# A change to a kernel

A Trainium2 kernel in Tile for eight cores. Each change is traced through the code before it is run; then its result is given, and at the end why.

## The inputs

From the reference program:

~~~python
D_MODEL = 1024
BATCH = 1
SEQ = 2048
DEPTH = 1
MEM_LEN = 256
CHUNK = 64
EPS = 1e-6
MLSTM_HEADS = 4
MLSTM_W = D_MODEL // 2
MLSTM_HD = MLSTM_W // MLSTM_HEADS
CONV_W = 4
F_BIAS_LO = 3.0
F_BIAS_HI = 6.0
GLA_HEADS = 4
GLA_WV = D_MODEL // 2
GLA_WK = GLA_WV // 2
GLA_DK = GLA_WK // GLA_HEADS
GLA_DV = GLA_WV // GLA_HEADS
GLA_RANK = 16
GLA_TAU = 16.0
XATTN_HEADS = 4
XATTN_HD = D_MODEL // XATTN_HEADS
D_FF = 4 * D_MODEL
IN_SPLITS = [MLSTM_W, MLSTM_W, MLSTM_W, MLSTM_W, MLSTM_HEADS, MLSTM_HEADS,
             GLA_WK, GLA_WK, GLA_WV, GLA_WV, GLA_RANK]
D_IN = sum(IN_SPLITS)
IN_SPLIT_IDX = [int(c) for c in np.cumsum(IN_SPLITS)[:-1]]
MIX_W = MLSTM_W + GLA_WV
kernel_name = 'hybrid_mlstm_gla_block'
_drawn_inputs = setup_float32
def setup_float32(seed: int = 0) -> dict:
    key = jax.random.key(0)
    ks = jax.random.split(key, 24)
    f32 = jnp.float32
    def nrm(k, shape, scale):
        return jax.random.normal(k, shape, f32) * scale
    def gain(k, shape):
        return 1.0 + 0.01 * jax.random.normal(k, shape, f32)
    f_bias = (jnp.linspace(F_BIAS_LO, F_BIAS_HI, MLSTM_HEADS, dtype=f32)[None]
              + nrm(ks[6], (DEPTH, MLSTM_HEADS), 0.01))
    return {
        'x': nrm(ks[0], (BATCH, SEQ, D_MODEL), 1.0),
        'mem': nrm(ks[1], (BATCH, MEM_LEN, D_MODEL), 1.0),
        'mix_norm_g': gain(ks[2], (DEPTH, D_MODEL)),
        'w_in': nrm(ks[3], (DEPTH, D_MODEL, D_IN), D_MODEL ** -0.5),
        'conv_w': nrm(ks[4], (DEPTH, CONV_W, 2 * MLSTM_W), CONV_W ** -0.5),
        'conv_b': nrm(ks[5], (DEPTH, 2 * MLSTM_W), 0.01),
        'mlstm_i_b': nrm(ks[7], (DEPTH, MLSTM_HEADS), 0.1),
        'mlstm_f_b': f_bias,
        'mlstm_norm_g': gain(ks[8], (DEPTH, MLSTM_W)),
        'gla_wa2': nrm(ks[9], (DEPTH, GLA_RANK, GLA_WK), GLA_RANK ** -0.5),
        'gla_ba': nrm(ks[10], (DEPTH, GLA_WK), 0.1),
        'gla_norm_g': gain(ks[11], (DEPTH, GLA_WV)),
        'w_out': nrm(ks[12], (DEPTH, MIX_W, D_MODEL), MIX_W ** -0.5),
        'xattn_norm_g': gain(ks[13], (DEPTH, D_MODEL)),
        'mem_norm_g': gain(ks[14], (DEPTH, D_MODEL)),
        'wq_x': nrm(ks[15], (DEPTH, D_MODEL, D_MODEL), D_MODEL ** -0.5),
        'wk_x': nrm(ks[16], (DEPTH, D_MODEL, D_MODEL), D_MODEL ** -0.5),
        'wv_x': nrm(ks[17], (DEPTH, D_MODEL, D_MODEL), D_MODEL ** -0.5),
        'wo_x': nrm(ks[18], (DEPTH, D_MODEL, D_MODEL), D_MODEL ** -0.5),
        'mlp_norm_g': gain(ks[19], (DEPTH, D_MODEL)),
        'w1': nrm(ks[20], (DEPTH, D_MODEL, D_FF), D_MODEL ** -0.5),
        'w2': nrm(ks[21], (DEPTH, D_FF, D_MODEL), D_FF ** -0.5),
        'final_norm_g': gain(ks[22], (D_MODEL,)),
    }
def setup_float32(seed=0):
    import zlib
    import numpy as np
    out = dict(_drawn_inputs(seed))
    spreads = {}
    factors = {'mix_norm_g': 5.368,
     'conv_b': 64.0,
     'mlstm_i_b': 64.0,
     'mlstm_norm_g': 200.0,
     'gla_ba': 3.067,
     'gla_norm_g': 35.018,
     'xattn_norm_g': 23.447,
     'mem_norm_g': 24.349,
     'mlp_norm_g': 177.225,
     'final_norm_g': 178.351}
    for name, (base, spread) in spreads.items():
        noise = np.random.default_rng([zlib.crc32(name.encode()), seed]).standard_normal(out[name].shape)
        drawn = base * np.exp(spread * noise) if base else spread * noise
        out[name] = __import__('jax').numpy.asarray(drawn.astype(out[name].dtype))
    for name, factor in factors.items():
        out[name] = (out[name] * factor).astype(out[name].dtype)
    return out
def setup_inputs():
    return {k: jnp.asarray(v).astype(jnp.bfloat16) for k, v in setup_float32(0).items()}
~~~

## The kernel

This version passes the check below. Parts that the changes do not touch are left out, as marked.

~~~python
import math
from concourse import mybir
import concourse.bass as bass
from concourse.libnrt import PhysicalAddress
from concourse.replica_groups import logical_to_physical_core_id
from concourse.kernels.custom_comms.operand import get_peer_info
A = mybir.AluOpType
AF = mybir.ActivationFunctionType
AX = mybir.AxisListType
BF = mybir.dt.bfloat16
F32 = mybir.dt.float32
H16 = mybir.dt.float16
LN16 = math.log(16.0)
EPS = 1e-6
NEG = -1.0e30
LNC = math.log(0.25 * 128 ** -0.5)
PE = mybir.EngineType.PE
PL = mybir.EngineType.Pool
CORE = ("core_a", "core_b", "hbm")
def input_shard_spec():
    return {
        "x": (None, CORE, None),
        "wk_x": (None, None, CORE),
        "wv_x": (None, None, CORE),
    }
def kernel(tc, ins, outs):
    nc = tc.nc
    out = outs[0]
    G = [list(range(8))]
# ... lines 30 to 33 left out
    with tc.sbuf_pool(name="cst", bufs=1) as cst, \
            tc.sbuf_pool(name="wp", bufs=1) as wp, \
            tc.psum_pool(name="ps", bufs=1) as ps:
        def mm_bank(name):
            return ps.tile([128, 512], F32, name=name, tag="mm", bufs=4)
        def tp_bank(name):
            return ps.tile([128, 8, 128], H16, name=name, tag="tp", bufs=2)
        def sm_bank(name):
            return ps.tile([128, 512], F32, name=name, tag="sm", bufs=2)
        mx_cm = tc.sbuf_pool(name="mix", bufs=1)
        mx_ = mx_cm.__enter__()
        wk = mx_
        DV, AC = mybir.EngineType.DVE, mybir.EngineType.Activation
        ms0 = tc.manual_schedule(engines={PE, PL, DV, AC})
        ms0.__enter__()
        xt = cst.tile([128, 2, 1024], BF, name="xt")
        for t in range(2):
            nc.sync.dma_start(out=xt[:, t, :], in_=x[t * 128:(t + 1) * 128, :])
        vec = cst.tile([50, 128], BF, name="vec")
        vec2 = cst.tile([32, 128], BF, name="vec2")
        voff = {}
        rows = [0, 0]
        def vload(which, key, ap, n):
            row = rows[which]
            (nc.sync, nc.gpsimd)[which].dma_start(out=(vec, vec2)[which][row:row + n, :], in_=ap)
            voff[key] = row + 50 * which
            rows[which] += n
# ... lines 61 to 64 left out
        W_ga = mx_.tile([128, 8, 16], BF, name="w_ga")
        W_if = mx_.tile([128, 8, 8], BF, name="w_if")
# ... lines 67 to 69 left out
        half = cst.tile([128, 16], F32, name="half")
        nc.vector.memset(half[:], -0.5)
        epsc = cst.tile([128, 1], F32, name="epsc")
        nc.vector.memset(epsc[:], EPS)
        ident = cst.tile([128, 128], BF, name="ident")
# ... lines 75 to 77 left out
        identh = cst.tile([128, 128], H16, name="identh")
        nc.vector.tensor_copy(identh[:], ident[:])
        ifb = mx_.tile([4, 2], BF, name="ifb")
        nc.gpsimd.dma_start(out=ifb[:, 0:1], in_=ins["mlstm_i_b"].rearrange("o h -> h o"))
        nc.gpsimd.dma_start(out=ifb[:, 1:2], in_=ins["mlstm_f_b"].rearrange("o h -> h o"))
        wa2 = mx_.tile([16, 256], BF, name="wa2")
        nc.gpsimd.dma_start(out=wa2[:], in_=ins["gla_wa2"][0])
        LV = cst.tile([128, 8, 2, 256], H16, name="LV", tag="x1")
        gW = mx_.tile([128, 8, 80], BF, name="gW")
        nc.vector.memset(gW[:], 0.0)
        Rt = mx_.tile([128, 256], F32, name="Rt")
        nc.vector.memset(Rt[:], 0.0)
        vA = mx_.tile([128, 2, 4, 129], H16, name="vA")
        nc.vector.memset(vA[:, :, :, 128:129], 1.0)
        Sb = mx_.tile([128, 2, 256], H16, name="Sb")
        nc.vector.memset(Sb[:], 0.0)
        RING = 9
        def chunk(name, pieces, shape=None, t=None):
            if t is None:
                t = wp.tile([128, 8, 512], BF, name=name, tag="ring", bufs=RING)
            v = t if shape is None else t[:].rearrange("p a b -> p (a b)")[:, 0:shape[0] * shape[1]].rearrange(
                "p (a b) -> p a b", a=shape[0])
            for (dst, src) in pieces:
                nc.sync.dma_start(out=v[:, dst[0]:dst[1], :], in_=src)
            return v
        def colchunk(name, w, c0, n, parts=4, t=None):
            step = 8 // parts
            return chunk(name, [((i * step, (i + 1) * step),
                                 w[i * step * 128:(i + 1) * step * 128, c0:c0 + n].rearrange("(k p) c -> p k c", p=128))
                                for i in range(parts)], shape=(8, n), t=t)
# ... lines 108 to 115 left out
        memkv = wp.tile([128, 8, 512], BF, name="memkv", tag="ring", bufs=RING)
# ... lines 117 to 122 left out
        fg = cst.tile([128, 1024], BF, name="fg")
# ... lines 124 to 128 left out
        vT = cst.tile([128, 84], F32, name="vT")
        vTb = cst.tile([128, 84], BF, name="vTb")
        def vecT(src, c0, n):
            vps = ps.tile([128, 8, 128], BF, name=f"vps{c0}", tag="tp", bufs=2)
            nc.tensor.transpose(vps[:, 0, 0:n], src[0:n, :], ident[0:n, 0:n])
            nc.vector.tensor_copy(vT[:, c0:c0 + n], vps[:, 0, 0:n])
            nc.vector.tensor_copy(vTb[:, c0:c0 + n], vT[:, c0:c0 + n])
        def vcol(key, i=0):
            return vT[:, voff[key] + i:voff[key] + i + 1]
        def rstd_of(ss, n, scale, name, P=128):
            r = wk.tile([P, n], F32, name=name)
            nc.vector.tensor_scalar(out=r[:], in0=ss, scalar1=scale, scalar2=EPS, op0=A.mult, op1=A.add)
            nc.gpsimd.tensor_tensor(out=r[:], in0=r[:], in1=half[0:P, 0:n], op=A.pow)
            return r
        junk = cst.tile([128, 1024], H16, name="junk")
        def tr_evac(xs, dst, gkey, name, P=128, ks=range(8), nd=5, idt=None, dt=H16, tag="tp", split=True):
            ks = list(ks)
            bufs = {"tp": 2, "mm": 4}[tag]
            ta = ps.tile([128, 8, 128], dt, name=name + "_tp", tag=tag, bufs=bufs)
            tb = ps.tile([128, 8, 128], dt, name=name + "_tq", tag=tag, bufs=bufs) if split else ta
# ... lines 149 to 160 left out
        def norm_r(src, name, P=128):
            ss = wk.tile([P, 1], F32, name=name + "_ss")
            nc.scalar.activation(junk[0:P, :], src, AF.Square, accum_out=ss[:])
            r = wk.tile([P, 1], F32, name=name + "_r")
            nc.scalar.activation(r[:], ss[:], AF.Ln, scale=1.0 / 1024, bias=epsc[0:P, :])
            nc.scalar.activation(r[:], r[:], AF.Exp, scale=-0.5)
            return r
        def rms2(sp, name):
            r = wk.tile([128, 1], F32, name=name)
            nc.vector.tensor_scalar(out=r[:], in0=sp[:, 0:1], scalar1=1.0 / 1024, scalar2=EPS, op0=A.mult, op1=A.add)
            nc.scalar.activation(r[:], sp[:, 1:2], AF.Ln, scale=1.0 / 1024, bias=r[:])
            nc.scalar.activation(r[:], r[:], AF.Exp, scale=-0.5)
            return r
        def norm_ss(src, name):
            ss = wk.tile([128, 1], F32, name=name + "_ss")
            nc.scalar.activation(junk[:], src, AF.Square, scale=1.0 / 32, accum_out=ss[:])
            return ss
        def norm_sc(src, r, name, P=128):
            xs = wk.tile([P, 1024], H16, name=name + "_xs", tag="xs3" if P == 3 else "xs128", bufs=1 if P == 3 else 2)
            nc.vector.tensor_scalar(out=xs[:], in0=src, scalar1=r[:, 0:1], scalar2=None, op0=A.mult)
            return xs
        def norm_xs(src, name, P=128, sq_dve=False, early=False):
            ss = wk.tile([P, 1], F32, name=name + "_ss")
            xs = wk.tile([P, 1024], H16, name=name + "_xs", tag="xs3" if P == 3 else "xs128", bufs=1 if P == 3 else 2)
# ... lines 185 to 189 left out
            if early:
                r = wk.tile([P, 1], F32, name=name + "_r")
# ... lines 192 to 199 left out
        hT = mx_.tile([128, 8, 260], H16, name="hT", tag="t4c")
        def warm(n):
            for i in range(n):
                nc.tensor.matmul(wu[:, 0:128], lhsT=ident[:], rhs=ident[:], start=True, stop=True)
        ifbf = mx_.tile([4, 2], F32, name="ifbf")
        rr = []
        for t in range(2):
            sp = wk.tile([128, 2], F32, name=f"xnss{t}")
# ... lines 208 to 220 left out
        dgc = mx_.tile([128, 8, 3, 128], H16, name="dgc", tag="dg")
# ... lines 222 to 226 left out
        identf = cst.tile([128, 128], F32, name="identf")
        nc.vector.tensor_copy(identf[:], ident[:])
        ones4 = mx_.tile([4, 128], F32, name="ones4")
        nc.vector.memset(ones4[:], 1.0)
        hx = mx_.tile([128, 8, 3], H16, name="hx")
        nc.vector.tensor_copy(hx[:], hT[:, :, 257:260])
        ms0.__exit__(None, None, None)
        EXK = cst.tile([128, 8, 512], H16, name="EXK")
        EXS = mx_.tile([128, 8, 772], H16, name="EXS")
        EXA = mx_.tile([128, 8, 10], F32, name="EXA")
        HX = mx_.tile([128, 8, 24], H16, name="HX")
        with tc.collective(replica_groups=G, shared_outs=[EXK[:], EXS[:], EXA[:], HX[:]], sems=4) as cc:
# ... lines 239 to 253 left out
            mask01 = mx_.tile([128, 384], H16, name="mask01")
# ... lines 255 to 258 left out
            seg = mx_.tile([128, 48], F32, name="seg")
# ... lines 260 to 262 left out
            def conv_mm(W, h, ci, name):
                u = mm_bank(name + "_u")
                for k in range(8):
                    nc.tensor.matmul(u[:, 0:259], lhsT=W[:, k, h * 128:(h + 1) * 128], rhs=hT[:, k, 1:260],
                                     start=(k == 0), stop=(k == 7))
                us = wk.tile([128, 260], H16, name=name + "_us", tag="cy", bufs=2)
                nc.scalar.copy(us[:, 0:259], u[:, 0:259])
                ub = wk.tile([128, 256], F32, name=name + "_ub", tag="cub", bufs=2)
                ubs[name] = nc.scalar.activation(ub[:], u[:, 3:259], AF.Identity, scale=vcol("cw", 24 + ci), bias=vcol("cb", ci))
                return us, ub
            def conv_out(uu, ci, dst, name):
                us, ub = uu
                y = sm_bank(name + "_y")
                for j in range(3):
                    nc.tensor.matmul(y[:, 0:256], lhsT=dgc[:, ci, j, :], rhs=us[:, j:j + 256], start=(j == 0), stop=(j == 2))
                nc.vector.tensor_tensor(out=ub[:], in0=ub[:], in1=y[:, 0:256], op=A.add)
                th = wk.tile([128, 256], F32, name=name + "_th", tag="cth", bufs=2)
                ta = nc.scalar.activation(th[:], ub[:], AF.Tanh, scale=0.5)
                return ta, nc.vector.scalar_tensor_tensor(out=dst, in0=th[:], scalar=1.0, in1=ub[:], op0=A.add,
                                                          op1=A.mult)
            def pair_proj(W, c0, dst, scale, name):
                u = mm_bank(name + "_u")
                for c in range(2):
                    for k in range(8):
                        nc.tensor.matmul(u[:, c * 256:(c + 1) * 256], lhsT=W[:, k, c0 + c * 128:c0 + (c + 1) * 128],
                                         rhs=hT[:, k, 4:260], start=(k == 0), stop=(k == 7))
                nc.scalar.activation(dst[:].rearrange("p c t -> p (c t)"), u[:], AF.Copy, scale=scale)
            def tok_proj(W, t, name, evac, mid=None):
                u = mm_bank(name)
                for k in range(8):
                    if mid is not None and k == 4:
                        mid()
                    nc.tensor.matmul(u[:], lhsT=hT[:, k, 4 + t * 128:132 + t * 128], rhs=W[:, k, :], start=(k == 0),
                                     stop=(k == 7))
                evac(u)
            kT = mx_.tile([128, 4, 256], H16, name="kT")
            qT = mx_.tile([128, 4, 256], H16, name="qT")
            gkT = mx_.tile([128, 2, 256], H16, name="gkT")
            gqT = mx_.tile([128, 2, 256], H16, name="gqT")
            gv = mx_.tile([128, 2, 512], H16, name="gv")
            def mv(t):
                tok_proj(W_mv, t, f"mv{t}", lambda u: nc.scalar.copy(
                    vA[:, t, :, 0:128], u[:].rearrange("p (h e) -> p h e", h=4)))
            def gvp(t):
                tok_proj(W_gv, t, f"gv{t}", lambda u: nc.scalar.copy(gv[:, t, :], u[:]))
            def ku(h):
                return conv_mm(W_mk, h, 4 + h, f"k{h}")
            def kd(h, us):
                return conv_out(us, 4 + h, kT[:, h, :], f"k{h}")
            def qu(h):
                return conv_mm(W_mq, h, h, f"q{h}")
            def qd_(h, us):
                return conv_out(us, h, qT[:, h, :], f"q{h}")
# ... lines 316 to 320 left out
            gaT = mx_.tile([16, 256], H16, name="gaT")
            ga_act = nc.scalar.copy(gaT[:], gps[64:80, 0:256])
            irow = mx_.tile([4, 256], F32, name="irow", tag="r4b")
            nc.vector.tensor_scalar(out=irow[:], in0=gps[0:4, 0:256], scalar1=ifbf[:, 0:1], scalar2=None, op0=A.add)
            zrow = mx_.tile([4, 256], F32, name="zrow", tag="r4a")
            zr_dve = nc.vector.tensor_scalar(out=zrow[:], in0=gps[32:36, 0:256], scalar1=ifbf[:, 1:2], scalar2=None, op0=A.add)
            onesg = mx_.tile([128, 256], F32, name="onesg")
            nc.vector.memset(onesg[:], 1.0)
            pid = nc.vector.partition_id()
            ptab = cst.tile([128, 16], F32, name="ptab")
            nc.vector.memset(ptab[:, 0:8], 1.0)
            nc.vector.memset(ptab[:, 8:16], 0.0)
            pm = cst.tile([128, 8], F32, name="pm")
# ... lines 334 to 340 left out
            def log_sigmoid(z, shape, name):
                az = wk.tile(shape, F32, name=name + "_a", **({"tag": "garg", "bufs": 2} if shape[0] == 128 else {}))
                nc.scalar.activation(az[:], z, AF.Abs)
                nc.scalar.activation(az[:], az[:], AF.Exp, scale=-1.0)
                lns.append(nc.scalar.activation(az[:], az[:], AF.Ln, bias=1.0))
                ls = az
                nc.vector.scalar_tensor_tensor(out=ls[:], in0=z, scalar=0.0, in1=az[:], op0=A.min, op1=A.subtract)
                return ls
            lf = log_sigmoid(zrow[:], [4, 256], "lf")
            zg = wk.tile([128, 512], F32, name="zg", tag="garg", bufs=2)
# ... lines 351 to 356 left out
            Frow = mx_.tile([4, 256], F32, name="Frow")
            nc.vector.tensor_tensor_scan(out=Frow[:], data0=onesg[0:4, :], data1=lf[:], initial=0.0, op0=A.mult, op1=A.add)
            nc.vector.tensor_tensor(out=Rt[0:4, :], in0=irow[:], in1=Frow[:], op=A.subtract)
            Arow = mx_.tile([4, 256], F32, name="Arow", tag="r4b")
            nc.vector.tensor_tensor_scan(out=Arow[:], data0=Rt[0:4, :], data1=Rt[0:4, :], initial=NEG, op0=A.max,
                                         op1=A.max)
            nAr = mx_.tile([4, 256], F32, name="nAr", tag="r4a")
            nc.vector.tensor_scalar(out=nAr[:], in0=Arow[:], scalar1=-1.0, scalar2=None, op0=A.mult)
            cc.wait_inc(semH, incH, acquire=[HX[:]])
            halo = nc.vector.tensor_scalar(out=hT[:, :, 1:4], in0=HX[:, ds((pid + 7) % 8, 1), :].rearrange(
                "p o (k s) -> p (o k) s", k=8), scalar1=pm[:, 0:1], scalar2=None, op0=A.mult)
            NB = mx_.tile([128, 4, 256], F32, name="NB", tag="NB")
            NB2 = mx_.tile([128, 4, 128], F32, name="NB2")
            nAd = nc.dram_tensor("nAd", [1, 4, 256], F32)
# ... lines 371 to 373 left out
            Bc = mx_.tile([128, 2, 256], F32, name="Bc")
# ... lines 375 to 380 left out
            fadiag = mx_.tile([4, 8], F32, name="fadiag")
# ... lines 382 to 387 left out
            cols = mx_.tile([128, 2, 96], F32, name="cols")
            for t in range(2):
                nc.tensor.transpose(cps[:, t * 96:(t + 1) * 96], Rt[0:96, t * 128:(t + 1) * 128], identf[0:96, 0:96])
            mine = mx_.tile([128, 772], H16, name="mine")
            minef = mx_.tile([128, 10], F32, name="minef")
            with tc.issue_after(halo.ins):
                nc.vector.tensor_copy(minef[:, 0:8], cps[:, 256:264])
                nc.vector.tensor_copy(cols[:].rearrange("p t c -> p (t c)"), cps[:, 0:192])
                wcol = mx_.tile([128, 2, 4], F32, name="wcol")
# ... lines 397 to 412 left out
            for half_ in (128, 64, 32):
                n = 128 // half_
                Bv = Bc[:].rearrange("p c (n two s) -> p (c n) two s", two=2, s=half_)
                arg = wk.tile([128, 2 * n, 2, half_], F32, name=f"ga{half_}", tag="garg", bufs=2)
# ... lines 417 to 419 left out
                E = wk.tile([128, 2 * n, 2, half_], H16, name=f"gE{half_}", tag=f"gE{half_}")
# ... lines 421 to 424 left out
            argd = wk.tile([128, 16, 32], F32, name="gad", tag="garg", bufs=2)
# ... lines 426 to 430 left out
            bl16 = mx_.tile([128, 2], F32, name="bl16")
            nc.vector.tensor_scalar(out=bl16[:], in0=minef[:, 8:10], scalar1=1.0 / 16, scalar2=None, op0=A.mult)
            kwT = wk.tile([128, 2, 256], H16, name="kwT", tag="kwT")
# ... lines 434 to 436 left out
            kw = wk.tile([128, 2, 2, 128], H16, name="kw", tag="xs3")
# ... lines 438 to 454 left out
            wks = mx_.tile([128, 2, 4, 128], H16, name="wks", tag="wks")
# ... lines 456 to 477 left out
            W_oq = [wp.tile([128, 8, 512], BF, name=n_, tag="ring", bufs=RING) for n_ in ("w_out0", "w_out1", "w_q0", "w_q1")]
# ... lines 479 to 486 left out
            for t in range(2):
                nc.gpsimd.tensor_scalar(out=mr[t][:], in0=mr[t][:], scalar1=EPS, scalar2=None, op0=A.add)
                nc.gpsimd.tensor_tensor(out=mr[t][:], in0=mr[t][:], in1=half[:, 0:1], op=A.pow)
            cc.wait_inc(semA, incA, acquire=[EXA[:]])
            with tc.issue_after(k2s.ins):
                sc = EXA
                dec = mx_.tile([128, 6, 8], F32, name="dec")
# ... lines 494 to 497 left out
                Pf = mx_.tile([128, 6, 8], F32, name="Pf")
# ... lines 499 to 501 left out
                Gs = mx_.tile([128, 6, 8], F32, name="Gs")
                nc.vector.tensor_tensor(out=Gs[:], in0=Pf[:, :, 7:8].to_broadcast([128, 6, 8]), in1=Pf[:], op=A.subtract)
                L = mx_.tile([128, 8, 4], F32, name="L")
                nc.vector.tensor_tensor(out=L[:], in0=sc[:, :, 0:4], in1=sc[:, :, 4:8], op=A.add)
                nc.vector.tensor_tensor(out=L[:], in0=L[:], in1=Gs[:, 0:4, :].rearrange("p n j -> p j n"), op=A.add)
                pneg = mx_.tile([128, 8], F32, name="pneg")
                nc.vector.tensor_scalar(out=pneg[:], in0=pm[:], scalar1=-1.0, scalar2=-NEG, op0=A.add, op1=A.mult)
                nc.vector.tensor_tensor(out=L[:], in0=L[:], in1=pneg[:].unsqueeze(2).to_broadcast([128, 8, 4]), op=A.add)
                m_in = mx_.tile([128, 4], F32, name="m_in")
                nc.vector.reduce_max(out=m_in[:], in_=L[:].rearrange("p j h -> p h j"), axis=AX.X)
                nc.vector.tensor_tensor(out=m_in[:], in0=m_in[:], in1=Pf[:, 0:4, 7], op=A.max)
                wj = mx_.tile([128, 8, 6], F32, name="wj")
# ... lines 514 to 520 left out
            ab = mx_.tile([128, 2, 3, 4], F32, name="ab")
            Ap = mx_.tile([128, 2, 4], F32, name="Ap")
# ... lines 523 to 533 left out
            dg = mx_.tile([128, 7, 6, 128], H16, name="dg", tag="dg")
# ... lines 535 to 546 left out
            Es = [wk.tile([128, 384], H16, name=f"E{h}", tag="E", bufs=4) for h in range(4)]
            def decay(h):
                nc.scalar.activation(Es[h][:, 0:256], NB[:, h, :], AF.Exp, bias=cols[:, 0, h:h + 1])
                nc.scalar.activation(Es[h][:, 256:384], NB2[:, h, :], AF.Exp, bias=cols[:, 1, h:h + 1])
# ... lines 551 to 553 left out
            tmo = mx_.tile([128, 2, 512], H16, name="tmo")
            ggr = mx_.tile([128, 2, 512], H16, name="ggr")
            def mo_evac(t, u):
                nc.scalar.activation(tmo[:, t, :], u[:], AF.Tanh, scale=0.5)
                nc.vector.tensor_scalar(out=tmo[:, t, :], in0=tmo[:, t, :], scalar1=1.0, scalar2=None, op0=A.add)
            def mo(t):
                tok_proj(W_mo, t, f"mo{t}", lambda u: mo_evac(t, u))
            tanh_last = []
            def gr_evac(t, u):
                th = wk.tile([128, 512], H16, name="grth", tag="grth", bufs=2)
                tanh_last.append(nc.scalar.activation(th[:], u[:], AF.Tanh, scale=0.5))
                nc.vector.scalar_tensor_tensor(out=ggr[:, t, :], in0=th[:], scalar=1.0, in1=u[:], op0=A.add, op1=A.mult)
            Ps = []
            def scoresT(h):
                sT = mm_bank(f"sT{h}")
                nc.tensor.matmul(sT[:, 0:256], lhsT=kT[:, h, 0:128], rhs=qT[:, h, 0:256], start=True, stop=True)
                nc.tensor.matmul(sT[:, 256:384], lhsT=kT[:, h, 128:256], rhs=qT[:, h, 128:256], start=True, stop=True)
                P = Es[h]
                nc.vector.scalar_tensor_tensor(out=P[:], in0=sT[:, 0:384], scalar=math.exp(LNC), in1=Es[h][:],
                                               op0=A.mult, op1=A.mult)
                Ps.append(P)
# ... lines 575 to 584 left out
            numl = mx_.tile([128, 2, 4, 129], F32, name="numl", tag="numl")
            for h in range(4):
                P = Ps[h]
# ... lines 588 to 595 left out
            with tc.issue_after(wjm.ins):
                for half_ in (128, 64, 32):
                    E = gargs[half_]
# ... lines 599 to 607 left out
            Eq = wk.tile([128, 16, 32], BF, name="Eq", tag="gE128")
            nc.scalar.activation(Eq[:], argd[:], AF.Exp, scale=1.0 / 16)
            Ek = wk.tile([128, 16, 32], BF, name="Ek", tag="gE64")
# ... lines 611 to 617 left out
            E0_ = wk.tile([128, 2, 256], H16, name="E0_", tag="gE32")
            nc.scalar.activation(E0_[:], Bc[:], AF.Exp, scale=1.0 / 16)
            q0 = mx_.tile([128, 2, 256], H16, name="q0")
            nc.vector.scalar_tensor_tensor(out=q0[:], in0=E0_[:], scalar=16.0, in1=gqT[:], op0=A.mult, op1=A.mult)
            def hs(tile_, h, a, b):
                p0 = (h % 2) * 64
                return tile_[p0:p0 + 64, h // 2, a:b]
            kw_ = dict(skip_group_check=True)
            PG = mx_.tile([128, 4, 384], H16, name="PG")
            def gla_scores(hp):
                hh = (2 * hp, 2 * hp + 1)
                ATs = {h: mm_bank(f"AT{h}") for h in hh}
                def mm(kt_, qt_, ka, kb, qa, qb, p0, c0, **flags):
                    for h in hh:
                        nc.tensor.matmul(ATs[h][p0:p0 + kb - ka, c0:c0 + qb - qa], lhsT=hs(kt_, h, ka, kb),
                                         rhs=hs(qt_, h, qa, qb), **flags, **kw_)
# ... lines 634 to 643 left out
                for i in range(8):
                    p0 = 32 * (i % 4)
                    mm(kd, qd, 32 * i, 32 * i + 32, 32 * i, 32 * i + 32, p0, p0 if i < 4 else 256 + p0, start=False,
                       stop=(i == 7))
                for h in hh:
                    nc.vector.tensor_tensor(out=PG[:, h, :], in0=ATs[h][:, 0:384], in1=mask01[:], op=A.mult)
            mT = mx_.tile([128, 8, 256], H16, name="mT", tag="t4a")
            mo(1)
            tok_proj(W_gr, 1, "gr1", lambda u: gr_evac(1, u), mid=lambda: gla_scores(0))
            tr_evac(mxs[0], mT[:, :, 0:128], "memg", "mn0", nd=4)
            gla_scores(1)
            mn_last = tr_evac(mxs[1], mT[:, :, 128:256], "memg", "mn1", nd=4)
            with tc.issue_after(mn_last.ins):
                nc.scalar.preload_act_table_set("natural_log_exp_and_others")
            cc.wait_inc(semS, incS, acquire=[EXS[:]])
            Cb = mx_.tile([128, 4, 129], H16, name="Cb")
            cb0 = sm_bank("cb0")
# ... lines 661 to 664 left out
            for (dst, b_, c0, n) in blk:
                for j in range(7):
                    nc.tensor.matmul(dst, lhsT=dg[:, j, b_, :], rhs=EXS[:, j, c0:c0 + n], start=(j == 0), stop=(j == 6))
            nc.vector.tensor_copy(Sb[0:64, :, 0:128], cb1[0:64, 0:256].rearrange("p (c e) -> p c e", c=2))
            nc.vector.tensor_copy(Sb[64:128, :, 128:256], cb1[64:128, 0:256].rearrange("p (c e) -> p c e", c=2))
            nc.scalar.copy(Cb[:, 0:3, :].rearrange("p h e -> p (h e)"), cb0[:, 0:387])
            nc.scalar.copy(Cb[:, 3, :], cb1[:, 256:385])
            x1 = cst.tile([128, 2, 1024], F32, name="x1", tag="x1")
            gm0 = voff["mng"]
            gmf = cst.tile([128, 8], F32, name="gmf")
            nc.vector.tensor_scalar(out=gmf[:], in0=vT[:, gm0:gm0 + 8], scalar1=0.5, scalar2=None, op0=A.mult)
            gmh = cst.tile([128, 8], BF, name="gmh")
            nc.vector.tensor_scalar(out=gmh[:], in0=vT[:, gm0:gm0 + 8], scalar1=0.5, scalar2=None, op0=A.mult)
            ys = []
            nums = wk.tile([128, 2, 4, 129], F32, name="nums", tag="NB")
            def ymm(t):
                y = wk.tile([128, 1024], H16, name=f"y{t}", tag="xs128", bufs=2)
                ys.append(y)
                og = mm_bank(f"og{t}")
                for h in range(4):
                    nc.tensor.matmul(og[:, h * 128:(h + 1) * 128], lhsT=PG[:, h, t * 128:(t + 1) * 128],
                                     rhs=gv[:, 0, h * 128:(h + 1) * 128], start=(h == 0), stop=False, **kw_)
                    if t == 1:
                        nc.tensor.matmul(og[:, h * 128:(h + 1) * 128], lhsT=PG[:, h, 256:384],
                                         rhs=gv[:, 1, h * 128:(h + 1) * 128], start=False, stop=False, **kw_)
                for c in range(2):
                    nc.tensor.matmul(og[:, c * 256:(c + 1) * 256], lhsT=q0[:, c, t * 128:(t + 1) * 128],
                                     rhs=Sb[:, c, :], start=False, stop=(c == 1), **kw_)
                ibs = []
                for hp in range(2):
                    ib = sm_bank(f"ib{t}{hp}")
                    ibs.append(ib)
                    for h2 in range(2):
                        h = hp * 2 + h2
                        nc.tensor.matmul(ib[:, h2 * 129:(h2 + 1) * 129], lhsT=qT[:, h, t * 128:(t + 1) * 128],
                                         rhs=Cb[:, h, :], start=True, stop=True)
                return y, og, ibs
            yst = {}
            def yel_a(t, y, og, ibs):
                num = nums[:, t]
                ss = wk.tile([128, 8], F32, name=f"hss{t}")
                rs = wk.tile([128, 8], F32, name=f"hr{t}")
                yst[t] = (ss, rs)
                for h in range(4):
                    nc.scalar.activation(junk[:, 128:256], og[:, h * 128:(h + 1) * 128], AF.Square,
                                         accum_out=ss[:, 4 + h:5 + h])
                nc.scalar.activation(rs[:, 4:8], ss[:, 4:8], AF.Ln, scale=1.0 / 128, bias=epsc[:])
                nc.scalar.activation(rs[:, 4:8], rs[:, 4:8], AF.Exp, scale=-0.5)
                for h in range(4):
                    nc.vector.scalar_tensor_tensor(out=num[:, h, :], in0=ibs[h // 2][:, h % 2 * 129:(h % 2 + 1) * 129],
                                                   scalar=ab[:, t, 1, h:h + 1], in1=numl[:, t, h, :], op0=A.mult,
                                                   op1=A.add)
                for h in range(4):
                    nc.vector.scalar_tensor_tensor(out=y[:, 512 + h * 128:640 + h * 128],
                                                   in0=og[:, h * 128:(h + 1) * 128], scalar=rs[:, 4 + h:5 + h],
                                                   in1=ggr[:, t, h * 128:(h + 1) * 128], op0=A.mult, op1=A.mult)
            def yel_b(t, y, og, ibs):
                num = nums[:, t]
                ss, rs = yst[t]
                for h in range(4):
                    nc.scalar.activation(junk[:, 0:128], num[:, h, 0:128], AF.Square, accum_out=ss[:, h:h + 1])
                rd = wk.tile([128, 4], F32, name=f"rd{t}")
                nc.vector.scalar_tensor_tensor(out=rd[:], in0=num[:, :, 128], scalar=-1.0, in1=num[:, :, 128],
                                               op0=A.mult, op1=A.max)
                nc.vector.tensor_tensor(out=rd[:], in0=rd[:], in1=ab[:, t, 2, :], op=A.max)
                nc.vector.scalar_tensor_tensor(out=rd[:], in0=rd[:], scalar=EPS, in1=rd[:], op0=A.mult, op1=A.mult)
                nc.vector.scalar_tensor_tensor(out=rs[:, 0:4], in0=ss[:, 0:4], scalar=1.0 / 128, in1=rd[:],
                                               op0=A.mult, op1=A.add)
                nc.scalar.activation(rs[:, 0:4], rs[:, 0:4], AF.Ln)
                nc.scalar.activation(rs[:, 0:4], rs[:, 0:4], AF.Exp, scale=-0.5)
                for h in range(4):
                    nc.vector.scalar_tensor_tensor(out=y[:, h * 128:(h + 1) * 128], in0=num[:, h, 0:128],
                                                   scalar=rs[:, h:h + 1], in1=tmo[:, t, h * 128:(h + 1) * 128],
                                                   op0=A.mult, op1=A.mult)
            ym0 = ymm(0)
            minek = cst.tile([128, 512], H16, name="minek")
            kvp = mm_bank("kvp")
            for k in range(8):
                nc.tensor.matmul(kvp[:, 0:256], lhsT=wkv[:, 0, k, :], rhs=mT[:, k, :], start=(k == 0), stop=(k == 7))
            ym1 = ymm(1)
            for t in range(2):
                for k in range(8):
                    nc.tensor.matmul(kvp[:, 256 + t * 128:384 + t * 128], lhsT=mT[:, k, t * 128:(t + 1) * 128],
                                     rhs=wkv[:, 1, k, :], start=(k == 0), stop=(k == 7))
            W_o = [colchunk(f"w_out{i}", ins["w_out"][0], i * 512, 512, t=W_oq[i]) for i in range(2)]
# ... lines 750 to 752 left out
            yT = mx_.tile([128, 2, 8, 128], H16, name="yT", tag="t4a")
            def y_tr(t, g, act=False):
                tp = tp_bank(f"yt{t}{g}")
                for k in range(4):
                    nc.tensor.transpose(tp[:, k, :], ys[t][:, (4 * g + k) * 128:(4 * g + k + 1) * 128], identh[:])
                if act:
                    for k in range(4):
                        nc.scalar.activation(yT[:, t, 4 * g + k], tp[:, k], AF.Copy, scale=gmf[:, 4 * g + k:4 * g + k + 1])
                else:
                    nc.vector.tensor_tensor(out=yT[:, t, 4 * g:4 * g + 4], in0=tp[:, 0:4],
                                            in1=gmh[:, 4 * g:4 * g + 4].unsqueeze(2).to_broadcast([128, 4, 128]), op=A.mult)
            def keep_clock(bank, n):
                for i in range(n):
                    nc.tensor.matmul(bank[:, 0:128], lhsT=ident[:], rhs=ident[:], start=True, stop=True)
            xT = cst.tile([128, 2, 8, 128], H16, name="xT")
            wos, sps = {}, {}
            def wo_g(t, i):
                if (t, i) not in wos:
                    wos[t, i] = mm_bank(f"wo{t}{i}")
                for k in (4, 5, 6, 7):
                    nc.tensor.matmul(wos[t, i][:], lhsT=yT[:, t, k, :], rhs=W_o[i][:, k, :], start=(k == 4), stop=False)
            def wo_m(t, i):
                o = wos[t, i]
                for k in range(4):
                    nc.tensor.matmul(o[:], lhsT=yT[:, t, k, :], rhs=W_o[i][:, k, :], start=False, stop=(k == 3))
                if i == 0:
                    sps[t] = wk.tile([128, 2], F32, name=f"x1ss{t}")
                xv = x1[:, t, i * 512:(i + 1) * 512]
                nc.vector.tensor_tensor(out=xv, in0=o[:], in1=xt[:, t, i * 512:(i + 1) * 512], op=A.add)
                nc.scalar.activation(junk[:, 0:512], xv, AF.Square, accum_out=sps[t][:, i:i + 1])
            xss = {}
            def x1_scale(t, r):
                xs = xt[:, t, :].bitcast(H16)
                nc.vector.tensor_scalar(out=xs, in0=x1[:, t, :], scalar1=r[:, 0:1], scalar2=None, op0=A.mult)
                xss[t] = xs
            wos[0, 0] = mm_bank("wo00")
            yel_a(0, *ym0)
            y_tr(0, 1)
            yel_b(0, *ym0)
            keep_clock(wos[0, 0], 8)
# ... lines 793 to 795 left out
            y_tr(0, 0)
            y_tr(1, 1, act=True)
            yel_b(1, *ym1)
            wos[1, 0] = mm_bank("wo10")
            keep_clock(wos[1, 0], 6)
            wo_m(0, 0)
            wo_m(0, 1)
            x1_scale(0, rms2(sps[0], "x1r0"))
            nc.scalar.copy(minek[:], kvp[:])
            incK = cc.remote_dma_broadcast_einops(EXK[:], minek[:], remote_sem=semK, repeat="R p f -> S p R f")
            y_tr(1, 0)
# ... lines 807 to 811 left out
            x1_scale(1, rms2(sps[1], "x1r1"))
            cc.wait_inc(semK, incK, acquire=[EXK[:]])
        ms.__exit__(None, None, None)
        mx_cm.__exit__(None, None, None)
        late_cm = tc.sbuf_pool(name="late", bufs=1, reuse_waits="tile")
        late = late_cm.__enter__()
        wk = late
        ms = tc.manual_schedule(engines={PE})
        ms.__enter__()
        qx = late.tile([128, 2, 8, 128], H16, name="qx")
        aT = late.tile([128, 2, 8, 128], H16, name="aT")
        x2 = x1
        x2T = late.tile([128, 2, 8, 128], BF, name="x2T")
        hT1 = late.tile([128, 32, 2, 128], BF, name="hT1")
        sm = wk.tile([128, 2, 4], F32, name="smx")
        mx = wk.tile([128, 2, 4], F32, name="mx")
        Pms = [wk.tile([128, 4, 256], H16, name=f"Pm{t}") for t in range(2)]
        def wq(t, i, mid=None):
            q_ = mm_bank(f"xq{t}{i}")
            for c in range(4):
                if mid is not None and c == 2:
                    mid()
                for k in range(8):
                    nc.tensor.matmul(q_[:, c * 128:(c + 1) * 128], lhsT=W_q[i][:, k, c * 128:(c + 1) * 128],
                                     rhs=xT[:, t, k, :], start=(k == 0), stop=(k == 7))
            nc.scalar.copy(qx[:, t, i * 4:(i + 1) * 4, :].rearrange("p c t -> p (c t)"), q_[:])
        def scores(t, i):
            s_ = mm_bank(f"sc{t}{i}")
            for h2 in range(2):
                h = i * 2 + h2
                for c in range(2):
                    nc.tensor.matmul(s_[:, h2 * 256:(h2 + 1) * 256], lhsT=qx[:, t, 2 * h + c, :],
                                     rhs=EXK[:, 2 * h + c, 0:256], start=(c == 0), stop=(c == 1))
            m_ = mx[:, t, i * 2:i * 2 + 2]
            nc.vector.reduce_max(out=m_, in_=s_[:].rearrange("p (h m) -> p h m", h=2), axis=AX.X)
            nc.vector.tensor_scalar(out=m_, in0=m_, scalar1=-1.0 / 16, scalar2=None, op0=A.mult)
            for h2 in range(2):
                h = i * 2 + h2
                nc.scalar.activation(Pms[t][:, h, :], s_[:, h2 * 256:(h2 + 1) * 256], AF.Exp, bias=mx[:, t, h:h + 1],
                                     scale=1.0 / 16, accum_out=sm[:, t, h:h + 1])
            nc.vector.reciprocal(sm[:, t, i * 2:i * 2 + 2], sm[:, t, i * 2:i * 2 + 2])
            for h2 in range(2):
# ... lines 854 to 856 left out
        def att_t(t):
            tps = [tp_bank(f"pt{t}{g}") for g in range(2)]
            PT = wk.tile([128, 8, 128], H16, name=f"PT{t}", tag="PT", bufs=2)
            for h in range(4):
                for m in range(2):
                    nc.tensor.transpose(tps[h // 2][:, h * 2 + m, :], Pms[t][:, h, m * 128:(m + 1) * 128], identh[:])
            nc.vector.tensor_copy(PT[:, 0:4], tps[0][:, 0:4])
            nc.scalar.copy(PT[:, 4:8], tps[1][:, 4:8])
            return PT
        def att_v(t, PT):
            for i in range(2):
                a_ = mm_bank(f"av{t}{i}")
                for c in range(4):
                    d = i * 4 + c
                    h = d // 2
                    for m in range(2):
                        nc.tensor.matmul(a_[:, c * 128:(c + 1) * 128],
                                         lhsT=EXK[:, d, 256 + m * 128:384 + m * 128], rhs=PT[:, h * 2 + m, :],
                                         start=(m == 0), stop=(m == 1))
                (nc.scalar.copy if i == 0 else nc.vector.tensor_copy)(
                    aT[:, t, i * 4:(i + 1) * 4, :].rearrange("p c t -> p (c t)"), a_[:])
        r2 = {}
        def xo(t):
            sp = wk.tile([128, 2], F32, name=f"x2ss{t}")
            xb = wk.tile([128, 1024], BF, name=f"x2b{t}")
            def part(i, mid=None):
                o = mm_bank(f"xo{t}{i}")
                for k in range(8):
                    if mid is not None and k == 6:
                        mid()
                    nc.tensor.matmul(o[:], lhsT=aT[:, t, k, :], rhs=W_xo[i][:, k, :], start=(k == 0), stop=(k == 7))
                xv = x2[:, t, i * 512:(i + 1) * 512]
                nc.vector.tensor_tensor(out=xv, in0=o[:], in1=xv, op=A.add)
                nc.scalar.copy(xb[:, i * 512:(i + 1) * 512], xv)
            def fin():
                for i in range(2):
                    nc.scalar.activation(junk[:, 0:512], x2[:, t, i * 512:(i + 1) * 512], AF.Square,
                                         accum_out=sp[:, i:i + 1])
                r = wk.tile([128, 1], F32, name=f"x2r{t}")
                nc.vector.tensor_scalar(out=r[:], in0=sp[:, 0:1], scalar1=1.0 / 1024, scalar2=EPS, op0=A.mult, op1=A.add)
                nc.vector.scalar_tensor_tensor(out=r[:], in0=sp[:, 1:2], scalar=1.0 / 1024, in1=r[:], op0=A.mult, op1=A.add)
                nc.vector.reciprocal(r[:], r[:])
                r2[t] = r
                return xb
            return part, fin
        def x2tr(t, xb, i):
            tr_evac(xb, x2T[:, t], "mlpg", f"x2n{t}{i}", ks=range(i * 4, i * 4 + 4), nd=3 - i, idt=ident, dt=BF, split=False)
        def w1(t, i):
            h_ = mm_bank(f"h1_{t}{i}")
            for c in range(4):
                for k in range(8):
                    nc.tensor.matmul(h_[:, c * 128:(c + 1) * 128], lhsT=W_1[i][:, k, c * 128:(c + 1) * 128],
                                     rhs=x2T[:, t, k, :], start=(k == 0), stop=(k == 7))
            r_ = wk.tile([128, 512], BF, name="relu", tag="relu", bufs=3)
            nc.scalar.activation(r_[:], h_[:], AF.Relu)
            nc.vector.tensor_tensor(out=hT1[:, i * 4:(i + 1) * 4, t, :],
                                    in0=r_[:].rearrange("p (c t) -> p c t", c=4),
                                    in1=r_[:].rearrange("p (c t) -> p c t", c=4), op=A.mult)
# ... lines 915 to 939 left out
        for n_ in (64, 32):
            fgr[n_] = late.tile([128, 8 * n_], BF, name=f"fgr{n_}")
# ... lines 942 to 944 left out
        OUTS = [late.tile([128, 8, 512 if i < 2 else 256], BF, name=f"OUT{i}") for i in range(6)]
        with tc.collective(replica_groups=G, shared_outs=[o_[:] for o_ in OUTS], sems=6) as cc:
# ... lines 947 to 954 left out
            for n_ in (64, 32):
                sel = late.tile([128, 128], F32, name=f"sel{n_}")
# ... lines 957 to 960 left out
                selb[n_] = late.tile([128, 128], BF, name=f"selb{n_}")
                nc.vector.tensor_copy(selb[n_][:], sel[:])
            x2g, r2g = [], []
            for (g, (s0, n_)) in enumerate(grps):
                xr = late.tile([128, 8 * n_], F32, name=f"x2g{g}")
                rr_ = late.tile([128, 1], F32, name=f"r2g{g}")
# ... lines 967 to 972 left out
            def send(fo, pieces, osl):
                for arm in tc.SwitchCoreId([PL, mybir.EngineType.SP], n=128):
# ... lines 975 to 983 left out
                    if rank == 0:
                        for (q, c0, n) in pieces:
                            cc.wait_inc(cc.sems[q], sum(bin(p_.peer_dma_mask).count("1") for p_ in to0),
                                        acquire=[OUTS[q][:]])
                            for (dst, src) in osl(q, c0, n):
                                nc.sync.dma_start(out=dst, in_=src)
            outv = out[0].rearrange("(r t p) d -> t p r d", t=2, p=128)
            sp = wk.tile([128, 2], F32, name="fss0")
            fo = wk.tile([128, 1024], BF, name="fo0")
# ... lines 993 to 1007 left out
            def finish(g, sp, xg):
# ... lines 1009 to 1011 left out
                fo = wk.tile([128, w_], BF, name=f"fog{g}")
                r = wk.tile([128, 1], F32, name=f"fr1{g}")
                sps_ = sm_bank(f"gsp{g}")
                if g < 2:
                    hl = wk.tile([128, 4], BF, name=f"hl{g}")
# ... lines 1017 to 1035 left out
            for (g, (s0, n_)) in enumerate(grps):
                w_ = 8 * n_
                hw = w_ // 2
                sp = wk.tile([128, 2], F32, name=f"gss{g}")
                xg = wk.tile([128, hw], F32, name=f"xg{g}")
# ... lines 1041 to 1064 left out
~~~

## The check

Each version is built for the chip and then run in the instruction-level simulator with its race detector on. The run must end, and the outputs must be finite and agree with the reference within bounds. A version can fail by a data race, a semaphore race, a deadlock, NaN or inf, wrong values, a read of memory that it has not written, or a refusal by the build. The simulator fills memory that was never written with NaN and refuses most reads of bytes that still belong to an earlier tile. Tile gives a tile its slot at its first write; tiles of one tag take their slots in the order in which the code first writes them, while other ready work may be reordered; a deadlock over slots is found when the kernel is built.

## Change 1, to the kernel above

~~~diff
--- before.py
+++ after.py
@@ -699,7 +699,7 @@
                         nc.tensor.matmul(ib[:, h2 * 129:(h2 + 1) * 129], lhsT=qT[:, h, t * 128:(t + 1) * 128],
                                          rhs=Cb[:, h, :], start=True, stop=True)
                 return y, og, ibs
-            yst = {}
+            yst, yex = {}, {}
             def yel_a(t, y, og, ibs):
                 num = nums[:, t]
                 ss = wk.tile([128, 8], F32, name=f"hss{t}")
@@ -709,20 +709,24 @@
                     nc.scalar.activation(junk[:, 128:256], og[:, h * 128:(h + 1) * 128], AF.Square,
                                          accum_out=ss[:, 4 + h:5 + h])
                 nc.scalar.activation(rs[:, 4:8], ss[:, 4:8], AF.Ln, scale=1.0 / 128, bias=epsc[:])
-                nc.scalar.activation(rs[:, 4:8], rs[:, 4:8], AF.Exp, scale=-0.5)
+                yex[t] = nc.scalar.activation(rs[:, 4:8], rs[:, 4:8], AF.Exp, scale=-0.5)
+                yg = wk.tile([128, 512], F32, name=f"yg{t}", tag="garg", bufs=2)
                 for h in range(4):
                     nc.vector.scalar_tensor_tensor(out=num[:, h, :], in0=ibs[h // 2][:, h % 2 * 129:(h % 2 + 1) * 129],
                                                    scalar=ab[:, t, 1, h:h + 1], in1=numl[:, t, h, :], op0=A.mult,
                                                    op1=A.add)
+                nc.vector.tensor_tensor(out=yg[:], in0=og[:], in1=ggr[:, t, :], op=A.mult)
+                nc.gpsimd.tensor_tensor(out=ntm[:, t], in0=num[:, :, 0:128],
+                                        in1=tmo[:, t, :].rearrange("p (h e) -> p h e", h=4), op=A.mult)
                 for h in range(4):
-                    nc.vector.scalar_tensor_tensor(out=y[:, 512 + h * 128:640 + h * 128],
-                                                   in0=og[:, h * 128:(h + 1) * 128], scalar=rs[:, 4 + h:5 + h],
-                                                   in1=ggr[:, t, h * 128:(h + 1) * 128], op0=A.mult, op1=A.mult)
+                    nc.vector.tensor_scalar(out=y[:, 512 + h * 128:640 + h * 128], in0=yg[:, h * 128:(h + 1) * 128],
+                                            scalar1=rs[:, 4 + h:5 + h], scalar2=None, op0=A.mult)
             def yel_b(t, y, og, ibs):
                 num = nums[:, t]
                 ss, rs = yst[t]
-                for h in range(4):
-                    nc.scalar.activation(junk[:, 0:128], num[:, h, 0:128], AF.Square, accum_out=ss[:, h:h + 1])
+                with tc.issue_after(yex[t].ins):
+                    for h in range(4):
+                        nc.scalar.activation(junk[:, 0:128], num[:, h, 0:128], AF.Square, accum_out=ss[:, h:h + 1])
                 rd = wk.tile([128, 4], F32, name=f"rd{t}")
                 nc.vector.scalar_tensor_tensor(out=rd[:], in0=num[:, :, 128], scalar=-1.0, in1=num[:, :, 128],
                                                op0=A.mult, op1=A.max)
@@ -733,16 +737,16 @@
                 nc.scalar.activation(rs[:, 0:4], rs[:, 0:4], AF.Ln)
                 nc.scalar.activation(rs[:, 0:4], rs[:, 0:4], AF.Exp, scale=-0.5)
                 for h in range(4):
-                    nc.vector.scalar_tensor_tensor(out=y[:, h * 128:(h + 1) * 128], in0=num[:, h, 0:128],
-                                                   scalar=rs[:, h:h + 1], in1=tmo[:, t, h * 128:(h + 1) * 128],
-                                                   op0=A.mult, op1=A.mult)
+                    nc.vector.tensor_scalar(out=y[:, h * 128:(h + 1) * 128], in0=ntm[:, t, h, :],
+                                            scalar1=rs[:, h:h + 1], scalar2=None, op0=A.mult)
+            ntm = wk.tile([128, 2, 4, 128], F32, name="ntm", tag="dg")
             ym0 = ymm(0)
             minek = cst.tile([128, 512], H16, name="minek")
             kvp = mm_bank("kvp")
             for k in range(8):
                 nc.tensor.matmul(kvp[:, 0:256], lhsT=wkv[:, 0, k, :], rhs=mT[:, k, :], start=(k == 0), stop=(k == 7))
             ym1 = ymm(1)
-            for t in range(2):
+            def kvp_v(t):
                 for k in range(8):
                     nc.tensor.matmul(kvp[:, 256 + t * 128:384 + t * 128], lhsT=mT[:, k, t * 128:(t + 1) * 128],
                                      rhs=wkv[:, 1, k, :], start=(k == 0), stop=(k == 7))
@@ -750,17 +754,17 @@
             W_q = [colchunk(f"w_q{i}", ins["wq_x"][0], i * 512, 512, t=W_oq[2 + i]) for i in range(2)]
             W_xo = [colchunk(f"w_xo{i}", ins["wo_x"][0], i * 512, 512) for i in range(2)]
             W_1 = [colchunk(f"w1_{i}", ins["w1"][0], i * 512, 512) for i in range(8)]
-            yT = mx_.tile([128, 2, 8, 128], H16, name="yT", tag="t4a")
-            def y_tr(t, g, act=False):
+            yT = mx_.tile([128, 2, 8, 128], H16, name="yT", tag="t4c")
+            def y_tr(t, g, nd):
                 tp = tp_bank(f"yt{t}{g}")
                 for k in range(4):
                     nc.tensor.transpose(tp[:, k, :], ys[t][:, (4 * g + k) * 128:(4 * g + k + 1) * 128], identh[:])
-                if act:
-                    for k in range(4):
-                        nc.scalar.activation(yT[:, t, 4 * g + k], tp[:, k], AF.Copy, scale=gmf[:, 4 * g + k:4 * g + k + 1])
-                else:
-                    nc.vector.tensor_tensor(out=yT[:, t, 4 * g:4 * g + 4], in0=tp[:, 0:4],
-                                            in1=gmh[:, 4 * g:4 * g + 4].unsqueeze(2).to_broadcast([128, 4, 128]), op=A.mult)
+                if nd:
+                    nc.vector.tensor_tensor(out=yT[:, t, 4 * g:4 * g + nd], in0=tp[:, 0:nd],
+                                            in1=gmh[:, 4 * g:4 * g + nd].unsqueeze(2).to_broadcast([128, nd, 128]),
+                                            op=A.mult)
+                for k in range(nd, 4):
+                    nc.scalar.activation(yT[:, t, 4 * g + k], tp[:, k], AF.Copy, scale=gmf[:, 4 * g + k:4 * g + k + 1])
             def keep_clock(bank, n):
                 for i in range(n):
                     nc.tensor.matmul(bank[:, 0:128], lhsT=ident[:], rhs=ident[:], start=True, stop=True)
@@ -785,25 +789,23 @@
                 xs = xt[:, t, :].bitcast(H16)
                 nc.vector.tensor_scalar(out=xs, in0=x1[:, t, :], scalar1=r[:, 0:1], scalar2=None, op0=A.mult)
                 xss[t] = xs
-            wos[0, 0] = mm_bank("wo00")
             yel_a(0, *ym0)
-            y_tr(0, 1)
+            y_tr(0, 1, 4)
+            kvp_v(0)
             yel_b(0, *ym0)
-            keep_clock(wos[0, 0], 8)
             yel_a(1, *ym1)
             wo_g(0, 0)
             wo_g(0, 1)
-            y_tr(0, 0)
-            y_tr(1, 1, act=True)
+            y_tr(0, 0, 2)
+            kvp_v(1)
+            nc.scalar.copy(minek[:], kvp[:])
+            incK = cc.remote_dma_broadcast_einops(EXK[:], minek[:], remote_sem=semK, repeat="R p f -> S p R f")
             yel_b(1, *ym1)
-            wos[1, 0] = mm_bank("wo10")
-            keep_clock(wos[1, 0], 6)
             wo_m(0, 0)
+            y_tr(1, 1, 0)
             wo_m(0, 1)
             x1_scale(0, rms2(sps[0], "x1r0"))
-            nc.scalar.copy(minek[:], kvp[:])
-            incK = cc.remote_dma_broadcast_einops(EXK[:], minek[:], remote_sem=semK, repeat="R p f -> S p R f")
-            y_tr(1, 0)
+            y_tr(1, 0, 2)
             wo_g(1, 0)
             wo_g(1, 1)
             wo_m(1, 0)
~~~

### Trace

1. The hunks in order.
 - `yst, yex = {}, {}` adds a Python dict.
 - `yel_a` keeps the gate `Exp` in `yex[t]`. It adds `yg` ([128,512] F32, tag "garg", bufs 2), one VectorE multiply of `og` by `ggr`, one GpSimd multiply into `ntm[:, t]`, and four `tensor_scalar` into the upper half of `y`.
 - `yel_b` wraps its squares in `tc.issue_after(yex[t].ins)` and forms the lower half of `y` from `ntm`.
 - `ntm` ([128,2,4,128] F32) takes tag "dg".
 - The second kvp loop becomes `kvp_v(t)`.
 - `yT` moves from tag "t4a" to "t4c".
 - `y_tr` takes a count `nd` that splits evacuation between VectorE and ScalarE.
 - The final sequence loses `keep_clock` and the early `wos` tiles. It moves `kvp_v`, the `minek` copy, the broadcast on `semK`, and `y_tr(1, 1)`.

2. Is the `yex` handle usable? `nc.scalar.activation` already returns a stored object (`ta`, `tanh_last`), and `halo.ins` shows the `.ins` form on a VectorE handle. The `Exp` is on ScalarE, as are the guarded squares, so the added edge points backward on one queue. `yel_a(t)` is called before `yel_b(t)` for both t, so the key exists. No cycle arises.

3. Does `yg` fit and get a slot? It is 512·4 = 2048 bytes. `zg` under "garg" is also 2048, as are `argd` (16·32·4) and the half_=128 `arg` (2·1·2·128·4), so the slot does not grow. The last earlier tenant printed is `argd`, read by `Eq` in the GLA stage, before any `yel_a`; the readers in lines 611 to 617 also precede it. The two new tiles are `yg0` and `yg1`. Each is read only by the four VectorE scalings directly after its write, so `yg1` cannot block `yg0`.

4. Are the new VectorE operands legal? `in0=og[:]` is PSUM and `in1=ggr[:, t, :]` is SBUF, so there is one PSUM tensor input, which the Trainium skill's PSUM page permits. The output is SBUF F32. All 512 columns of `og` were written: h=0..3 covers 0:128 to 384:512, then c=0,1 adds. The scaling reads `rs[:, 4+h:5+h]`, a [128,1] F32 column written by the `Exp` on ScalarE. Tile tracks that cross-engine read. Algebra: (og·ggr)·rs equals the old (og·rs)·ggr up to rounding, and the intermediate is F32, so finite range is not at risk.

5. Is the GpSimd multiply legal? `num[:, :, 0:128]` is a [128,4,128] view of `nums` (row 129), in SBUF F32. `tmo[:, t, :]` rearranged is [128,4,128] H16 in SBUF. The output `ntm[:, t]` is [128,4,128] F32. No operand is PSUM. Elementwise work is slow there but permitted. `tmo` was finished by `mo_evac` for both t earlier, and `num` by the four VectorE ops just above, writing all 129 columns per h. Later `num` is only read (squares, column 128), so no writer collides with the GpSimd read.

6. Does `ntm` on "dg" overlay live data? Sizes: `dgc` 8·3·128·2 = 6144, `dg` 7·6·128·2 = 10752, `ntm` 2·4·128·4 = 4096; the slot stays 10752. The readers of `dg` are the `blk` matmuls with `lhsT=dg[:, j, b_, :]`, j=0..6, all before `ymm(0)`. The first write to `ntm` is in `yel_a(0)`, and `num` there depends on `Cb`, which comes after those matmuls. `ntm[:,0]` is written in `yel_a(0)` and read in `yel_b(0)`; `ntm[:,1]` likewise for t=1. The name `ntm` is bound after the `def`s but before the first call. This reuse holds.

7. Does `yT` on "t4c" overlay live data? `hT` is 8·260·2 = 4160 bytes and `yT` is 2·8·128·2 = 4096. The last printed reads of `hT` are `mo(1)` and `gr1` in `tok_proj`, before `ymm`. The old tag "t4a" belongs to `mT`, which `kvp_v(1)` now reads after the first `yT` write in `y_tr(0, 1, 4)`. With t4a, TensorE would have faced a cycle: `wo_g(0, 0)` waits for `yT`, `yT` waits for `kvp_v(1)`, and that sits behind `wo_g`. The tag move removes it. Whether an omitted line puts another tile on t4c is not visible.

8. Do the "mm" banks (4) rotate without deadlock? First writes go og0, kvp, og1, wo00, wo01, wo10, wo11.
 - og0, kvp, og1 and wo00 take four slots; `wo_g(0, 0)` creates wo00 itself now, through `if (t, i) not in wos`.
 - wo01 can take og0's slot once og0 is free. Its readers are the squares and the `yg` multiply of `yel_a(0)`, all upstream of `y_tr(0, 1)`.
 - wo10 can take kvp's or og1's slot. og1 is read only in `yel_a(1)`, and kvp is read by the `minek` copy, which now precedes `wo_g(1, 0)`. wo11 takes another of the released slots.
 No tile waits for a reader that comes later on a blocked queue.

9. Are the "sm" and "tp" banks safe? ib10 and ib11 in `ymm(1)` wait for the `num` ops of `yel_a(0)`, which need only ib00, ib01, `ab` and `numl`. VectorE reaches them without anything from `ymm(1)`. For "tp" the order is yt01, yt00, yt11, yt10 with two slots; yt11 needs yt01 evacuated (VectorE, before `yel_b(0)`), and yt10 needs yt00 evacuated.

10. Is kvp correct when split? Each `kvp_v(t)` is a closed group with k=0 start and k=7 stop at columns 256:384 or 384:512. The Trainium skill's PSUM page says a start clears bits of the whole bank, not data. The earlier groups are complete, so they keep their sums. `minek` copies after `kvp_v(1)`, so all 512 columns are written.

11. Does splitting `y_tr(0, 0, 2)` over two engines collide? VectorE reads tp[:,0:2] and ScalarE reads tp[:,2:4] of one 2 KiB bank. The Trainium skill's PSUM page counts read against read as a collision. Tile serialises two engines' accesses to one bank within a tensor, and this is one tile, so they are ordered. `y_tr(1, 1, 0)` skips VectorE and writes k=0..3 on ScalarE. `y_tr(1, 0, 2)` again covers 0,1 and 2,3. All four chunks are written in each call.

12. Could the four queues block each other?
 - TensorE runs yt01, kvp_v(0), wo_g(0,·), yt00, kvp_v(1), wo_m(0,0), yt11, wo_m(0,1), yt10.
 - yt00 needs `yel_b(0)`, which needs squares on ScalarE and `ntm[:,0]`.
 - ScalarE then does yel_a(1) squares, yt00's half, the `minek` copy, yel_b(1) squares, the x1 square, yt11 copies.
 - VectorE does yel_a(1), yt00's half, yel_b(1), then the x1 additions.
 Each wait points to earlier code.

13. Does the earlier broadcast disturb anything? It reads `minek` after the ScalarE copy and fills `EXK`, which has its own tag and is read only after `cc.wait_inc(semK, incK, ...)`, still at the end. One send and one wait remain. Removing `keep_clock` drops dummy matmuls with no reader; no wait went with them.

14. No fault was found. The riskiest new access is the write of `yT` into the bytes of `hT` while `mT` is still live. It closes because the last printed `hT` reads are in `tok_proj` for "mo1" and "gr1", and Tile holds the new tile until they finish. Remaining doubt lies with omitted tenants of t4c and the omitted surrounding lines. The forecast is a pass.

Verdict before the run: it passes the check (chance of passing: 85 in 100).

### Result

The version passed the check.

## Why change 1 passed

A near version deadlocked:

~~~text
concourse.bass_interp.DeadlockException: Deadlock detected!
Tile yT_1163 (needed by I-1189, InstTensorTensor from kernel.py::763) is waiting for a slot of tag 't4a' of pool 'mix' (bufs=1); all of that tag's slots are held by mT_875.
Tile w1_2_1133 (needed by I-1134, InstDMACopy from kernel.py::101) is waiting for a slot of tag 'ring' of pool 'wp' (bufs=9); all of that tag's slots are held by memkv_185, w1_0_1123, w1_1_1128, w_out0_660, w_out1_661, w_q0_662, w_q1_663, w_xo0_1113, w_xo1_1118.
If the tiles on a line above must be live at the same time, raise bufs= for their tag or give some of them another tag.
[cut]
~~~

From that version to this one:

~~~diff
--- before.py
+++ after.py
@@ -755,5 +755,5 @@
             W_xo = [colchunk(f"w_xo{i}", ins["wo_x"][0], i * 512, 512) for i in range(2)]
             W_1 = [colchunk(f"w1_{i}", ins["w1"][0], i * 512, 512) for i in range(8)]
-            yT = mx_.tile([128, 2, 8, 128], H16, name="yT", tag="t4a")
+            yT = mx_.tile([128, 2, 8, 128], H16, name="yT", tag="t4c")
             def y_tr(t, g, nd):
                 tp = tp_bank(f"yt{t}{g}")
~~~

The place most likely to break is the storage of `yT`. The change delays the second half of the memory-value product: `kvp_v(1)`, which reads `mT` through `lhsT=mT[:, k, t * 128:(t + 1) * 128]`, now follows `y_tr(0, 1, 4)`, `wo_g(0, 0)` and `wo_g(0, 1)`. `mT` holds the only slot of "t4a" until those matmuls finish.

The near version differs only in `tag="t4a"` for `yT`. Its message says that `yT_1163`, needed by the tensor_tensor I-1189, waits for the "t4a" slot held by `mT_875`. That write is the evacuation in `y_tr(0, 1, 4)`. `wo_g` reads its result and stands before `kvp_v(1)` on TensorE, whose order `manual_schedule` likely fixes; so `mT` is never released. The "ring" line, `w1_2_1133` waiting, is likely a consequence: the slots of `w_out0` and the others free only after later matmuls.

The deciding rule, from the section on the check and the message, is that a tile gets its slot at its first write, and a one-slot tag must be released first. `tag="t4c"` gives `yT` the slot of `hT`, whose last printed reads, `mo(1)` and the "gr1" `tok_proj`, come before `ymm(0)`. Before the change, both kvp halves preceded `y_tr`, so "t4a" was safe there.

On a chip. No chip run of this version is shown, and a pass in the simulator leaves that open.

The trace in hindsight. The forecast was right, and step 7 decided it: it named the cycle `yT`, `kvp_v(1)`, `wo_g`. The near version's message shows the link from `yT` to the slot that `mT` holds; the links through `wo_g` and `kvp_v(1)` are read from the code. Recounted: `hT` 4160 bytes, `yT` 4096, "dg" 10752 against 4096 for `ntm`, `yg` 2048.

Step 12's order lists are incomplete, not false: ScalarE's list stops at "yt11 copies", before the second x1 square from `wo_m(0, 1)`, and VectorE's "then the x1 additions" omits `x1_scale` and the `yt10` half. The conclusion stands.

Step 7's doubt about omitted tenants of "t4c" rested on left-out lines; the pass settles it for the checker. No second fault was named.

To carry over. When a change moves the last reader of a one-slot tile behind work that needs a new tile of the same tag, check whether the new tile's first write must wait for that reader; here a tag with an already finished tenant avoids the cycle.
